# A change to a kernel

A Trainium2 kernel in Tile. Each change is traced through the code before it is run; then its result is given, and at the end why.

## The inputs

From the reference program:

~~~python
D_MODEL = 1024
BATCH = 1
SEQ = 512
DEPTH = 2
GRID_W = 64
CTX_LEN = 256
HEAD_DIM = 64
GROUP_WIDTH = D_MODEL // 4
D_MIX = 4 * GROUP_WIDTH
BLOCK = 128
WINDOW = 128
A_HEADS = GROUP_WIDTH // HEAD_DIM
A_KV = A_HEADS // 2
B_HEADS = GROUP_WIDTH // HEAD_DIM
B_KV = B_HEADS // 2
C_HEADS = GROUP_WIDTH // HEAD_DIM
C_DK = HEAD_DIM
C_DV = HEAD_DIM
C_CHUNK = 128
M_HEADS = GROUP_WIDTH // HEAD_DIM
M_HEADDIM = HEAD_DIM
M_GROUPS = 2
M_DSTATE = 128
M_CONV = 3
M_CHUNK = 128
M_WIDTH = M_HEADS * M_HEADDIM
CONV_CH = M_WIDTH + 2 * M_GROUPS * M_DSTATE
D_FF = 4 * D_MODEL
ROPE_BASE = 10000.0
EPS = 1e-6
SPLIT_SIZES = (
    A_HEADS * HEAD_DIM, A_KV * HEAD_DIM, A_KV * HEAD_DIM,
    B_HEADS * HEAD_DIM, B_KV * HEAD_DIM, B_KV * HEAD_DIM,
    C_HEADS * C_DK, C_HEADS * C_DK, C_HEADS * C_DV, C_HEADS * C_DV,
    4 * C_HEADS,
    M_WIDTH, M_WIDTH, M_GROUPS * M_DSTATE, M_GROUPS * M_DSTATE,
    2 * M_HEADS,
)
N_IN = int(sum(SPLIT_SIZES))
~~~

The reference program's inputs, by name, type and shape:

~~~text
x: float32 [1, 512, 1024]
c: float32 [1, 1024]
ctx: float32 [1, 256, 1024]
c_ctx: float32 [1024]
w_ada: float32 [2, 1024, 6144]
b_ada: float32 [2, 6144]
g_norm1: float32 [2, 1024]
g_norm2: float32 [2, 1024]
w_in: float32 [2, 1024, 3096]
sink_a: float32 [2, 4]
g_q_b: float32 [2, 64]
g_k_b: float32 [2, 64]
b_igate: float32 [2, 2, 4]
b_fgate: float32 [2, 2, 4]
g_mlstm: float32 [2, 256]
conv_w: float32 [2, 3, 768]
conv_b: float32 [2, 768]
a_log: float32 [2, 2, 4]
dt_bias: float32 [2, 2, 4]
d_skip: float32 [2, 4]
g_ssm: float32 [2, 256]
w_out: float32 [2, 1024, 1024]
w_ff1: float32 [2, 1024, 4096]
w_ff2: float32 [2, 4096, 1024]
g_final: float32 [1024]
~~~

## The kernel

This version passes the check below. Parts that the changes do not touch are left out, as marked.

~~~python
from contextlib import ExitStack
import concourse.bass as bass
import concourse.tile as tile
from concourse import mybir
from concourse._compat import with_exitstack
F32 = mybir.dt.float32
F32R = mybir.dt.float32r
I32 = mybir.dt.int32
BF16 = mybir.dt.bfloat16
AF = mybir.ActivationFunctionType
ALU = mybir.AluOpType
AX = mybir.AxisListType
PSUM = bass.MemoryType.PSUM
DRAM = bass.MemoryType.DRAM
P = 128
NL = 512
NX = 256
NT = NX + NL
NJ = NT // P
DEPTH = 2
EPS = 1e-6
BIG = 1e30
LN2 = 0.6931471805599453
C_BADA, C_G1, C_G2, C_CW, C_CB, C_GM, C_GS, C_GB, C_GF = 0, 48, 56, 64, 82, 88, 90, 92, 94
NPC = 102
R_SINK, R_GATE, R_ALOG, R_DSK = 0, 4, 28, 36
NPR = 40
K_ID, K_LE, K_GE, K_HI = 0, 128, 256, 384
NCST = 386
G_CQ, G_CK, G_CO, G_DX, G_DB, G_DC, G_CV, G_AQ, G_ABK, G_BQ, G_ABV = range(11)
FILL_D = ((1.0, 0.75, 0.42, 1.0, 4.6), (0.24, 0.75, 1.15, 0.7, 5.2))
FILL_C = ((0.5, 0.75, 1.0, 2.0), (0.57, 0.75, 1.3, 3.2))
FILL_CB = ((2.3, 0.4, 2.0, 4.0, 2.72), (0.67, 0.34, 1.34, 4.0, 0.94))
FILL_A = ((2.94, 4.67), (5.1, 7.62))
ORDERS = ([0, 1, 2, 3, 4, 5], [1, 0, 5, 4, 3, 2])
@with_exitstack
def tile_hybrid_backbone(ctx, tc, xin, cin, wada, wopen, win0, win, wout, wf1, wf2, pcol, prow, cst, rope, out):
    nc = tc.nc
    V, S, G, TE, SY = nc.vector, nc.scalar, nc.gpsimd, nc.tensor, nc.sync
    sb = ctx.enter_context(tc.tile_pool(name="sb", bufs=1))
    ps = ctx.enter_context(tc.tile_pool(name="ps", bufs=1, space=PSUM))
    dr = ctx.enter_context(tc.tile_pool(name="dr", bufs=1, space=DRAM))
    cnt = [0]
    def T(shape, dt=F32, tag=None, bufs=1, name=None):
        cnt[0] += 1
        nm = f"{name or tag}_{cnt[0]}"
        return sb.tile(list(shape), dt, tag=tag or nm, bufs=bufs, name=nm)
    slots = [0]
    def k6(role, shape, dt=F32, name="k6"):
        return T(shape, dt, f"k6_{slots[0][role]}", 1, name)
    def k3(shape, dt=F32R, name="k3"):
        return T(shape, dt, "k3", 16, name)
    def k4(shape, dt=F32, name="k4"):
        return T(shape, dt, "k4", 4, name)
    def ta(shape, dt=F32, name="ta"):
        return T(shape, dt, "ta", 5, name)
    def tf(shape, dt=F32, name="tf"):
        return T(shape, dt, "tf", 3, name)
    def th_(shape, dt=F32, name="th"):
        return T(shape, dt, "th", 4, name)
    def sm(shape, tag, dt=F32, bufs=1):
        return T(shape, dt, "s_" + tag, bufs, tag)
    def pt(shape, tag, bufs):
        cnt[0] += 1
        return ps.tile(list(shape), F32, tag=tag, bufs=bufs, name=f"{tag}_{cnt[0]}")
    def bulk(shape=(P, 512)):
        return pt(shape, "bulk", 2)
    def mx(shape=(P, 512)):
        return pt(shape, "mx", 2)
    def s2():
        return pt((P, 2, 512), "s2", 2)
    def mm(o, l, r, start=True, stop=True):
        return TE.matmul(o, lhsT=l, rhs=r, start=start, stop=stop)
    def act(o, i, f, bias=None, scale=1.0, accum=None):
        kw = {}
        if bias is not None:
            kw["bias"] = bias
        if accum is not None:
            kw["accum_out"] = accum
        return S.activation(o, i, f, scale=scale, **kw)
    def tt(o, a, b, op):
        return V.tensor_tensor(o, a, b, op)
    def ts(o, a, s1, s2_, op0, op1=None):
        if op1 is None:
            return V.tensor_scalar(o, a, s1, None, op0)
        return V.tensor_scalar(o, a, s1, s2_, op0, op1)
    def stt(o, a, s, b, op0, op1):
        return V.scalar_tensor_tensor(o, a, s, b, op0, op1)
    def bc(ap, shape, axis=-1):
        return ap.unsqueeze(len(ap.shape) if axis == -1 else axis).to_broadcast(list(shape))
    cs = T((P, NCST), name="cst")
    cc = sm((P, 8, 2), "cc")
# ... lines 93 to 96 left out
    def load_row(l):
        SY.dma_start(prs[l], prow[l:l + 1, :].to_broadcast([P, NPR]))
    for q in range(4):
        SY.dma_start(xr[q], xin[:, 2 * q:2 * q + 2, :])
# ... lines 101 to 103 left out
    SY.dma_start(pcs[0], pcol[0])
    ident = cs[:, K_ID:K_ID + P]
    ones = T((P, 1), name="ones")
    G.memset(ones, 1.0)
    onesb = T((P, 1), BF16, name="onesb")
    G.memset(onesb, 1.0)
    zer = T((P, 1), name="zer")
    G.memset(zer, 0.0)
# ... lines 112 to 121 left out
    stt(sil, sth, 1.0, sil, ALU.add, ALU.mult)
    V.tensor_copy(idb, ident)
    ts(mkp, cs[:, K_LE:K_LE + P], BIG, -BIG, ALU.mult, ALU.add)
    ts(mkn, cs[:, K_GE:K_GE + P], BIG, -BIG, ALU.mult, ALU.add)
    last_dma = [None]
    def wload(srcs):
        res = []
        for src in srcs:
            _, nk, n = src.shape
            per = 4 if n <= P else 2
            step = per if n <= 256 else 1
            for k in range(0, nk, per):
                h = T((P, per, n), F32R, "wh", 6)
                lo = T((P, per, n), F32R, "wl", 6)
                for q in range(0, per, step):
                    raw = T((P, step, n), F32, "wraw", 4)
                    last_dma[0] = SY.dma_start(raw, src[:, k + q:k + q + step, :]).ins
                    hv, lv = h[:, q:q + step], lo[:, q:q + step]
                    act(hv, raw, AF.Copy)
                    tt(lv, raw, hv.bitcast(F32), ALU.subtract)
                res += [(h[:, q, :], lo[:, q, :]) for q in range(per)]
        return res
    def rsq(out_, src, scale, eps):
        n = src.shape[1]
        v = sm((P, 24), "rv")[:, 0:n]
        y = sm((P, 24), "ry")[:, 0:n]
        w = sm((P, 24), "rw")[:, 0:n]
        ts(v, src, scale, eps, ALU.mult, ALU.add)
        ts(y.bitcast(I32), v.bitcast(I32), -0.5, float(0x5F3759DF), ALU.mult, ALU.add)
        tt(w, y, y, ALU.mult)
        tt(w, w, v, ALU.mult)
        stt(w, w, -10.0 / 3.0, w, ALU.add, ALU.mult)
        stt(y, w, 5.0, y, ALU.add, ALU.mult)
        tt(w, y, y, ALU.mult)
        stt(w, w, -0.5 * 0.375 ** 3, v, ALU.mult, ALU.mult)
        stt(out_, w, 1.5 * 0.375, y, ALU.add, ALU.mult)
    LAT = slice(NX, NT)
    CTX = slice(0, NX)
    MAPS = (tuple(range(12)), (7, 1, 5, 3, 9, 2, 6, 10, 8, 4, 0, 11))
    XOUT_ROLES = (3, 4, 0, 11)
    slots[0] = MAPS[0]
    raw_roles = [0, 1, 2, 4, 5, 6, 7, 8]
    def ada_rows(o, k, w):
        for g in range(4):
            i, m = g % 2, g // 2
            mm(o[32 * g:32 * g + 32, :], silw[:, 2 * (k + i):2 * (k + i) + 32], w[:, i, m * P:(m + 1) * P], k == 0, k == 6)
    def ada_cols(l, cb, row, oc):
        TE.transpose(oc, row, ident)
        r = sm((P, 2, 2), "adr", bufs=2)
        V.tensor_reduce(r, oc.rearrange("p (m g i v) -> p v m g i", m=2, g=2, v=2)[:, :, :, :, 0], AX.X, ALU.add)
        tt(mods[l][:, :, 2 * cb:2 * cb + 2], r,
           pcs[l][:, C_BADA + 2 * cb:C_BADA + 2 * cb + 2].unsqueeze(1).to_broadcast([P, 2, 2]), ALU.add)
    def ada_load(i, cb):
        raws = []
        for kh in range(2):
            raws.append(k6(raw_roles[(2 * i + kh) % 8], (P, 4, 256), name="adaw"))
            SY.dma_start(raws[kh], wada[0, cb, kh])
        return raws
    def ada_first(raws, cb):
        pt_ = mx((P, 256))
        o, oc = pt_[:, 0:P], pt_[:, P:256]
        for kh in range(2):
            for k in range(0, 4, 2):
                ada_rows(o, 4 * kh + k, raws[kh][:, k:k + 2, :])
        row = T((P, P), F32, "adrow", 2)
        act(row, o, AF.Copy)
        ada_cols(0, cb, row, oc)
    ada0 = {"i": 8, "raws": None, "pend": None}
    def ada0_load():
        cb = ada0["i"]
        if cb < 24 and ada0["raws"] is None:
            ada0["raws"] = [T((P, 2, 256), F32, "ada", 4) for _ in range(4)]
            for q in range(4):
                SY.dma_start(ada0["raws"][q], wada[0, cb, q // 2][:, 2 * (q % 2):2 * (q % 2) + 2, :])
    def ada0_finish():
        if ada0["pend"] is not None:
            cb, row = ada0["pend"]
            ada_cols(0, cb, row, bulk((P, P)))
            ada0["pend"] = None
    def ada0_step():
        ada0_finish()
        cb = ada0["i"]
        if cb >= 24:
            return
        o = bulk((P, P))
        for q in range(4):
            ada_rows(o, 2 * q, ada0["raws"][q])
        row = T((P, P), F32, "adrow", 2)
        act(row, o, AF.Copy)
        ada0.update(i=cb + 1, raws=None, pend=(cb, row))
    ada_state = {"i": 0, "pend": None}
    def ada_finish():
# ... lines 214 to 219 left out
        for v in range(nv):
            for m in range(2):
                for t, part in enumerate(parts[v]):
                    mm(ap_[:, v, m:m + 1], part[:, m * P:(m + 1) * P], ones if nv == 2 else onesb, t == 0, t == len(parts[v]) - 1)
        for v in range(nv):
            tt(mods[1][:, v, 2 * cb:2 * cb + 2], ap_[:, v, :], pcs[1][:, C_BADA + 2 * cb:C_BADA + 2 * cb + 2], ALU.add)
    def ada_step():
# ... lines 227 to 231 left out
        with tc.high_priority(offset=-1000000):
            acc = k4((P, nv, 2, 256), name="acc")
            for q in range(4):
                w = ta((P, 2, 256), name="adar")
                SY.dma_start(w, wada[1, cb, q // 2][:, 2 * (q % 2):2 * (q % 2) + 2, :])
                for v in range(nv):
                    dst = acc[:, v] if q == 0 else ta((P, 2, 256), name="adap")
                    for r in range(2):
                        act(dst[:, r, :], w[:, r, :], AF.Copy, scale=sil[:, 2 * q + r, v:v + 1])
# ... lines 241 to 254 left out
    def feat(W, m, acts, sl, tile=bulk):
        o = tile((P, sl.stop - sl.start))
        ms = slice(m * P, (m + 1) * P)
        n = len(W)
        for k in range(n):
            h, lo = W[k]
            ah, al = acts[k]
            mm(o, h[:, ms], ah[:, sl], k == 0, False)
            mm(o, h[:, ms], al[:, sl], False, False)
            mm(o, lo[:, ms], ah[:, sl], False, k == n - 1)
        return o
    def tok_group(W, j, acts, n):
        o = bulk((P, n))
        js = slice(j * P, (j + 1) * P)
        for k in range(8):
            h, lo = W[k]
            ah, al = acts[k]
            mm(o, ah[:, js], h, k == 0, False)
            mm(o, ah[:, js], lo, False, False)
            mm(o, al[:, js], h, False, k == 7)
        return o
    def split_act(src, h, lo, sl):
        act(h[:, sl], src, AF.Copy)
        tt(lo[:, sl], src, h[:, sl].bitcast(F32), ALU.subtract)
    class Rms:
        def __init__(self, n, group=8, eng=V, tile=tf, late=False):
            self.n, self.nj, self.i, self.group, self.eng, self.tile, self.late = n, n // P, 0, group, eng, tile, late
            self.col, self.parts = None, []
        def add(self, x):
            q = self.tile((P, self.n), name="sq")
            act(q, x, AF.Square)
            if self.i % self.group == 0:
                self.part = q
            else:
                self.eng.tensor_tensor(self.part, self.part, q, ALU.add)
            self.i += 1
            if self.i % self.group == 0 or self.i == 8:
                self.parts.append(self.part)
                if not self.late:
                    self.sums()
        def sums(self):
            for part in self.parts:
                first, last = self.col is None, self.i == 8 and part is self.parts[-1]
                if first:
                    self.col = mx((P, self.nj))
                for i in range(self.nj):
                    mm(self.col[:, i:i + 1], part[:, i * P:(i + 1) * P], ones, first and i == 0, last and i == self.nj - 1)
            self.parts = []
        def row(self):
            self.sums()
            r = sm((P, 4), "rc", bufs=2)[:, 0:self.nj]
            rsq(r, self.col, 1.0 / 1024.0, EPS)
            row = mx((P, self.n))
            for i in range(self.nj):
                mm(row[:, i * P:(i + 1) * P], r[:, i:i + 1].to_broadcast([P, P]), ident)
            return row
    def norm_scale(l, v, g0, sc0, cs_=slice(0, 8)):
        s = sm((P, 8), "sc", bufs=4)
        stt(s[:, cs_], mods[l][:, v, sc0 + cs_.start:sc0 + cs_.stop], 1.0, pcs[l][:, g0 + cs_.start:g0 + cs_.stop], ALU.add, ALU.mult)
        return s
    def norm_chunk(xv, sl, s, sh, row, h, lo, pool=False):
        t = ta((P, sl.stop - sl.start), name="xn")
        stt(t, xv, s, row, ALU.mult, ALU.mult)
        if pool:
            act(t, t, AF.Identity, bias=sh)
            act(h[:, sl], t, AF.Copy)
            G.tensor_tensor(lo[:, sl], t, h[:, sl].bitcast(F32), ALU.subtract)
            return
        act(h[:, sl], t, AF.Identity, bias=sh)
        stt(lo[:, sl], t, sh, h[:, sl].bitcast(F32), ALU.add, ALU.subtract)
    class Stream:
        def __init__(self):
            self.gen, self.credit, self.total = None, 0.0, 0.0
        def start(self, granules, total):
            assert self.gen is None
            self.gen, self.credit, self.total, self.gate = self._run(granules), 0.0, total, None
        def _run(self, granules):
            nxt = granules[0][0]()
            for i, (_, groups, *gate) in enumerate(granules):
                W = nxt
                if i + 1 < len(granules):
                    nxt = granules[i + 1][0]()
                if gate:
                    yield gate[0]
                for g in groups:
                    yield from g(W)
        def fill(self, t):
            self.credit += t
            self.total -= t
            while self.credit > 0 and self.gen is not None:
                if self.gate is not None and not self.gate():
                    return
                self.gate = None
# ... lines 348 to 358 left out
        def flush(self):
            self.fill(1e9)
            assert self.gen is None
# ... lines 362 to 364 left out
    def g_feat(m, acts, sl, evac):
        def run(W):
# ... lines 367 to 370 left out
            for k in range(len(W)):
                if todo is not None and k == len(W) // 2:
                    todo()
                h, lo = W[k]
# ... lines 375 to 390 left out
                mm(o, ah[:, js], h, k == 0, False)
                mm(o, ah[:, js], lo, False, False)
                mm(o, al[:, js], h, False, k == 7)
                if k < 7:
                    yield n / 800.0
            evac(o)
            yield n / 800.0
        return run
    def g_do(f, t=0.05):
        def run(W):
            f()
            yield t
        return run
    xspill = dr.tile([P, 8, NL], F32, name="xspill")
    def new_h():
        return [(k3((P, NT), name="h"), k3((P, NT), name="hl")) for _ in range(8)]
    def norm1(st, sl, v):
        row = st.row()
        s = norm_scale(1, v, C_G1, 8)
        for c in range(8):
            norm_chunk(xr[c // 2][:, c % 2, sl], sl, s[:, c:c + 1], mods[1][:, v, c:c + 1], row, *hs[c], pool=c % 2 == 0)
    def norm_out(st, sl, last):
        row = st.row()
        r = T((P, 2, 256), F32, "ada", 4, "fr")[:, 0, :]
        act(r, row, AF.Copy)
        for q in range(4):
            t = ta((P, 2, 256), name="fin")
            for m in range(2):
                if last and (q, m) not in ((1, 1), (2, 1), (3, 1)):
                    tt(t[:, m, :], xr[q][:, m, sl], row, ALU.mult)
                else:
                    G.tensor_tensor(t[:, m, :], xr[q][:, m, sl], r, ALU.mult)
            SY.dma_start(out[:, 2 * q:2 * q + 2, sl.start - NX:sl.stop - NX], t)
    nst = {}
    for l in range(DEPTH):
        slots[0] = MAPS[l]
        need = l < DEPTH - 1
        pc_, pr_, md = pcs[l], prs[l], mods[l]
        first_tok = [2, 3, 4, 5, 0, 1]
        out_tok = first_tok if need else list(range(2, 6))
        segs_out = [LAT, CTX] if need else [LAT]
        def snake(segs):
            return [(0, sl) for sl in segs] + [(1, sl) for sl in segs[::-1]]
        if l == 0:
            raws0 = [ada_load(i, (4, 0)[i]) for i in range(2)]
            W0 = wload([wopen[i, 0] for i in range(2)])
            col = mx((P, NJ))
            for q in range(4):
                sq = [k3((P, NT), F32, name="sq") for _ in range(2)]
                for i in range(2):
                    act(sq[i], xr[q][:, i, :], AF.Square)
                for sl in (LAT, CTX):
                    tt(sq[0][:, sl], sq[0][:, sl], sq[1][:, sl], ALU.add)
                    for j in range(sl.start // P, sl.stop // P):
                        mm(col[:, j:j + 1], sq[0][:, j * P:(j + 1) * P], ones, q == 0 and j == 2, q == 3 and j == 1)
            rj = sm((P, NJ), "rj")
            rsq(rj, col, 1.0 / 1024.0, EPS)
            prow_ = s2()
            for j in first_tok:
                i = (j - 2) % NJ
                mm(prow_[:, i // 4, (i % 4) * P:(i % 4 + 1) * P], rj[:, j:j + 1].to_broadcast([P, P]), ident)
            rowx = k4((P, NT), name="rowx")
            rows = [rowx[:, LAT], rowx[:, CTX]]
            prows = [prow_[:, 0, :], prow_[:, 1, 0:NX]]
            hs = new_h()
            pav, pf = [s2(), bulk()], [s2(), bulk()]
            def cond(q, raws=None):
                for i in range(2):
                    cb = (4 + q, q)[i]
                    ada_first(raws[i] if raws else ada_load(2 * q + i, cb), cb)
            cond(0, raws0)
            for l_ in range(DEPTH):
                load_row(l_)
            SY.dma_start(pcs[1], pcol[1])
            def stage(q, sl):
                i = 0 if sl is LAT else 1
                s = norm_scale(l, i, C_G1, 8, slice(2 * q, 2 * q + 2))
                for c in (2 * q, 2 * q + 1):
                    norm_chunk(xr[c // 2][:, c % 2, sl], sl, s[:, c:c + 1], md[:, i, c:c + 1], (rows if q else prows)[i], *hs[c], pool=c % 2 == 1)
                if q == 0:
                    act(rows[i], prows[i], AF.Copy)
            for q in range(4):
                for sl in (LAT, CTX):
                    stage(q, sl)
                W = wload([wopen[i, q] for i in range(2)]) if q else W0
                WT, WF = W[:2], W[2:]
                if q < 3:
                    cond(q + 1)
                else:
                    ada0_load()
                for k in (2 * q, 2 * q + 1):
                    ah, al = hs[k]
                    h, lo = WT[k % 2]
                    for j in first_tok:
                        o = pav[0][:, (j - 2) // 2, 256 * (j % 2):256 * (j % 2) + 256] if j >= 2 else pav[1][:, 256 * j:256 * j + 256]
                        js = slice(j * P, (j + 1) * P)
                        mm(o, ah[:, js], h, k == 0 and j % 2 == 0, False)
                        mm(o, ah[:, js], lo, False, False)
                        mm(o, al[:, js], h, False, k == 7 and j % 2 == 1)
                    h, lo = WF[k % 2]
                    for m in range(2):
                        ms = slice(m * P, (m + 1) * P)
                        parts = [(pf[0][:, m, :], LAT, k == 0, k == 7),
                                 (pf[1][:, 256 * m:256 * m + 256], CTX, k == 0 and m == 0, k == 7 and m == 1)]
                        for o, sl, first, _ in parts:
                            mm(o, h[:, ms], ah[:, sl], first, False)
                            mm(o, h[:, ms], al[:, sl], False, False)
                        for o, sl, _, last in parts:
                            mm(o, lo[:, ms], ah[:, sl], False, last)
        def granule(g, m=None):
            ms = slice(0, 256) if m is None else slice(m * P, (m + 1) * P)
            return wload([win[l, g, kh][:, :, ms] for kh in range(2)])
        def rotate(pp, g, a, rp):
            qs = tf((P, NL), name="qs")
            for b in range(4):
                o_ = slice(32 * b, 32 * b + 32)
                i_ = slice(32 * (b ^ 1), 32 * (b ^ 1) + 32)
# ... lines 508 to 515 left out
        def put_q(src, eo, sl):
            E, O = eo[0][:, sl], eo[1][:, sl]
            act(E[0:64], src[0:64], AF.Copy)
            act(O[64:128], src[64:128], AF.Copy)
            tt(E[64:128], src[0:64], E[0:64].bitcast(F32), ALU.subtract)
            tt(O[0:64], src[64:128], O[64:128].bitcast(F32), ALU.subtract)
        def put_k(src, khl_, sl):
            for b in range(2):
                own = slice(64 * b, 64 * b + 64)
                oth = slice(64 - 64 * b, 128 - 64 * b)
                H, L = khl_[b][:, 0, sl], khl_[b][:, 1, sl]
                act(H[own], src[own], AF.Copy)
                tt(L[own], src[own], H[own].bitcast(F32), ALU.subtract)
                V.tensor_copy(H[oth], H[own].bitcast(F32))
                act(L[oth], L[own].bitcast(F32), AF.Copy)
        def load_rope():
            rp = k4((P, 2, NL), name="rope")
            SY.dma_start(rp, rope)
            return rp
# ... lines 535 to 539 left out
        def attend_s(a, kv, j):
# ... lines 541 to 546 left out
            else:
                band = [b for b in (j - 1, j, j + 1) if 2 <= b < NJ]
            nk = NX + P * len(band)
            blocks = [0, 1] + band
            b0 = band[0] * P if band else NX
            half = nk // 2 if nk > 512 else nk
            nb = nk // half
# ... lines 554 to 557 left out
            for e in range(2):
                sp = s2()
                q = eo[e][:, js]
                for b in range(nb):
                    segs = []
                    lo_, hi_ = b * half, (b + 1) * half
                    if lo_ < NX:
                        segs.append((0, lo_, min(hi_, NX) - lo_))
                    if hi_ > NX:
                        s0 = max(lo_, NX)
                        segs.append((s0 - lo_, b0 + s0 - NX, hi_ - s0))
                    if len(segs) == 2 and segs[1][1] == segs[0][1] + segs[0][2]:
                        segs = [(0, segs[0][1], segs[0][2] + segs[1][2])]
                    mms = []
# ... lines 572 to 574 left out
                    if a == "A":
                        for i, bl in enumerate(blocks):
                            if bl >= 2 and bl != j:
                                mk = mkp if bl < j else mkn
                                k0, k1 = i * P, (i + 1) * P
# ... lines 580 to 586 left out
                hd = 2 * kv + e
                V.tensor_reduce(me, sv, AX.XY, ALU.max)
                if a == "A":
                    ts(me, me, -0.125, nsk[:, hd:hd + 1], ALU.mult, ALU.min)
# ... lines 591 to 601 left out
            R = th_((P, P), name="R")
            V.tensor_copy(R.rearrange("p (e v) -> p e v", e=2), bc(den, (P, 2, 64)))
            return a, kv, j, blocks, Ps, R
        def attend_v(st, yt, mid, f):
            a, kv, j, blocks, Ps, R = st
            js = slice(j * P, (j + 1) * P)
            pv = mx((P, 512))
            nblk = len(blocks)
            def pv_round(i0, n2, pth, ptl):
                for i in range(n2):
                    bl = blocks[i0 + i]
                    mm(pv[:, 0:256], VS[a][:, kv, bl, :], pth[:, i, :], i0 + i == 0, False)
                    mm(pv[:, 0:256], VS[a][:, kv, bl, :], ptl[:, i, :], False, i0 + i == nblk - 1)
            prev = None
            for i0 in range(0, nblk, 2):
                n2 = min(2, nblk - i0)
                tp = mx((P, n2, 2, P))
                for i in range(n2):
                    for e in range(2):
                        TE.transpose(tp[:, i, e, :], Ps[e][:, (i0 + i) * P:(i0 + i + 1) * P], ident)
                ptl = ta((P, n2, 256), F32R, name="ptl")
                pth = ta((P, n2, 256), F32R, name="pth")
                tpf = tp.rearrange("p i e q -> p i (e q)")
                act(pth, tpf, AF.Copy)
# ... lines 626 to 633 left out
            pv_round(*prev)
            TE.transpose(pv[:, 256:384], R, ident)
            tm = th_((P, P), name="tm")
            act(tm[0:64], pv[64:128, 0:P], AF.Copy)
# ... lines 638 to 648 left out
                def mid():
                    if i + 1 < len(units):
                        cur[0] = attend_s(a, *units[i + 1])
# ... lines 652 to 656 left out
        VS = {a: k6(r, (P, 2, NJ, P), F32R, name="VS") for a, r in (("A", 4), ("B", 5))}
# ... lines 658 to 661 left out
        def q_a(m, sl, pp):
            put_q(rotate(pp, None, tf((P, NL), name="ra"), rp) if sl is LAT else pp, eos["A", m], sl)
        def v_ab(o, j0, n):
            ov = o.rearrange("p (j a b v) -> p a b j v", a=2, b=2, v=64)
            for ai, a in enumerate("AB"):
                act(VS[a][:, :, j0:j0 + n, 0:64], ov[:, ai], AF.Copy)
                tt(VS[a][:, :, j0:j0 + n, 64:128], ov[:, ai], VS[a][:, :, j0:j0 + n, 0:64].bitcast(F32), ALU.subtract)
        if l == 0:
            xr = None
            W = wload([win[l, G_AQ, kh][:, :, P:256] for kh in range(2)])
            v_ab(pav[1], 0, 2)
            put_k(pf[1][:, 0:256], khl["A"], CTX)
            q_a(0, CTX, pf[1][:, 256:512])
            put_k(rotate(pf[0][:, 0, :], None, tf((P, NL), name="ra"), rp), khl["A"], LAT)
            q_a(0, LAT, pf[0][:, 1, :])
            for i in range(2):
                v_ab(pav[0][:, i, :], 2 + 2 * i, 2)
            for sl in segs_out:
                q_a(1, sl, feat(W, 0, hs, sl, mx))
            ada0_step()
        else:
            W = granule(G_ABV)
            WK = granule(G_ABK, 0)
            pav = s2()
            for k in range(8):
                ah, al = hs[k]
                h, lo = W[k]
                for j in range(2, NJ):
                    o = pav[:, (j - 2) // 2, 256 * (j % 2):256 * (j % 2) + 256]
                    js = slice(j * P, (j + 1) * P)
                    mm(o, ah[:, js], h, k == 0 and j % 2 == 0, False)
                    mm(o, ah[:, js], lo, False, False)
                    mm(o, al[:, js], h, False, k == 7 and j % 2 == 1)
            norm1(nst[0], CTX, 1)
            for q in range(4):
                SY.dma_start(xspill[:, 2 * q:2 * q + 2, :], xr[q][:, :, LAT])
            xr = None
            put_k(rotate(feat(WK, 0, hs, LAT), None, tf((P, NL), name="ra"), rp), khl["A"], LAT)
            for i in range(2):
                v_ab(pav[:, i, :], 2 + 2 * i, 2)
            for j in range(2):
                v_ab(tok_group(W, j, hs, 256), j, 1)
            put_k(feat(WK, 0, hs, CTX), khl["A"], CTX)
            W = granule(G_AQ)
            for m in range(2):
                q_a(m, LAT, feat(W, m, hs, LAT))
        GT = sm((P, NJ, 24), "GT")
# ... lines 709 to 715 left out
        drows = dr.tile([P, P], F32, name="drows", tag="drows", bufs=2)
        drv = drows.rearrange("(q r) t -> q (r t)", r=32)
        dt = u
        def gates():
            X = th_((P, NJ, 16), name="X")
# ... lines 721 to 738 left out
            ts(X[:, :, 0:8], u[:, :, 0:8], -1.0, None, ALU.mult)
            stt(X[:, :, 8:16], u[:, :, 8:16], -1.0, an.unsqueeze(1).to_broadcast([P, NJ, 8]), ALU.mult, ALU.mult)
            ln, d_ = u[:, :, 0:8], e[:, :, 0:8]
            ts(d_, u[:, :, 8:16], 1e-30, None, ALU.max)
# ... lines 743 to 750 left out
            mm(cp[:, 48:96], cs[:, K_GE:K_GE + P], X[:, :, 1::2])
            mm(cp[:, 96:192], ones.to_broadcast([P, P]), X)
            for d in range(2):
                V.tensor_copy(cum[:, :, d::2], cp[:, d * 48:(d + 1) * 48].rearrange("p (j c) -> p j c", j=NJ))
            V.tensor_copy(tot, cp[:, 96:192].rearrange("p (j c) -> p j c", j=NJ))
            tt(aS, GT[:, :, 0:8], cum[:, :, 0:8], ALU.subtract)
            R = th_((P, P), name="R")
# ... lines 758 to 762 left out
            rt = bulk((P, P))
            TE.transpose(rt, R, ident)
            RS = th_((P, P), name="RS")
            V.tensor_copy(RS, rt)
            V.tensor_tensor_scan(RS[0:24, :], zer[0:24].to_broadcast([24, P]), rt[0:24, :], -BIG, op0=ALU.add, op1=ALU.max)
            V.tensor_tensor_scan(RS[32:56, ::-1], zer[32:56].to_broadcast([24, P]), rt[32:56, ::-1], -BIG, op0=ALU.add, op1=ALU.max)
            yield
            me_ps = bulk((P, 48))
            mm(me_ps[:, 0:24], RS[:, 127:128].to_broadcast([P, P]), cs[:, K_ID:K_ID + 24])
            mm(me_ps[:, 24:48], RS[:, 0:1].to_broadcast([P, P]), cs[:, K_ID + 32:K_ID + 56])
            ME = sm((P, NJ, 8), "ME")
            for d in range(2):
# ... lines 775 to 785 left out
            MR = th_((P, 64), name="MR")
# ... lines 787 to 790 left out
            mr_ps = bulk((64, P))
            TE.transpose(mr_ps, MR, ident)
            tt(RS[0:64], RS[0:64], mr_ps, ALU.max)
            SY.dma_start(drows, RS)
            yield
            mt_ps = bulk((P, P))
            TE.transpose(mt_ps, RS, ident)
            tt(E4[:, 0], aS, Mm, ALU.subtract)
            tt(E4[:, 1], mp, Mm, ALU.subtract)
# ... lines 800 to 837 left out
        def ev_z(j):
            def run(o):
                if zs_[0] is None:
                    zs_[0] = k6(1, (P, NJ, 256), name="zs")
                tt(GT[:, j, :], o[:, 0:24], pr_[:, R_GATE:R_GATE + 24], ALU.add)
                if j in out_tok:
                    th = tf((P, 256), name="thz")
                    act(th, o[:, 24:280], AF.Tanh, scale=0.5)
                    stt(zs_[0][:, j, :], th, 1.0, o[:, 24:280], ALU.add, ALU.mult)
            return run
        def ev_conv(i, m, sl):
            def run(pp):
                if fD[i] is None:
                    fD[i] = k6((2, 9, 10)[i], (P, 2, NT), name="fD")
                c, n = 2 * i + m, sl.stop - sl.start
                uu = fD[i][:, m, sl]
                act(uu, pp, AF.Identity, scale=cwh[:, 6 + c:7 + c], bias=cwh[:, 18 + c:19 + c])
                stt(uu[:, 1:n], pp[:, 0:n - 1], cwh[:, c:c + 1], uu[:, 1:n], ALU.mult, ALU.add)
                stt(uu[:, 0:n - 1], pp[:, 1:n], cwh[:, 12 + c:13 + c], uu[:, 0:n - 1], ALU.mult, ALU.add)
                th = tf((P, n), name="thd")
                act(th, uu, AF.Tanh)
                stt(uu, th, 1.0, uu, ALU.add, ALU.mult)
            return run
        grs = [(lambda: wload([win0[l]]),
                spread([g_tok(j, hs, 280, ev_z(j)) for j in first_tok] + [gstep], 2))]
        for i, g in enumerate((G_DX, G_DB, G_DC)):
            gs = []
            od = snake([LAT, CTX] if need or i < 2 else [LAT])
            gs = [g_feat(m, hs, sl, ev_conv(i, m, sl)) for m, sl in od]
            gs = gs[:len(od) // 2] + [gstep] + gs[len(od) // 2:] + [gstep]
# ... lines 868 to 877 left out
        def ev_v(j):
            def run(o):
                if "v1" not in kv_t:
                    kv_t["v1"] = k6(0, (P, NJ, 4, 65), name="v1")
                    G.memset(kv_t["v1"][:, :, :, 64:65], 1.0)
                act(kv_t["v1"][:, j, :, 0:64], o.rearrange("p (h v) -> p h v", v=64), AF.Copy)
            return run
        def ev_c(name, role, m, sl, scale):
            def run(o):
                if name not in kv_t:
                    kv_t[name] = k6(role, (P, 2, NT), name=name)
                act(kv_t[name][:, m, sl], o, AF.Copy, scale=scale)
            return run
        grs = [(lambda: granule(G_CV), spread([g_tok(j, hs, 256, ev_v(j)) for j in first_tok], 1)),
               (lambda: granule(G_CK), spread([g_feat(m, hs, sl, ev_c("kT", 2, m, sl, 1.0)) for m, sl in snake([LAT, CTX])], 1)),
               (lambda: granule(G_CQ), spread([g_feat(m, hs, sl, ev_c("qT", 6, m, sl, 0.125)) for m, sl in snake(segs_out)], 1))]
        stream.start(grs, 6 * t_tok + 2 * (t_lat + t_ctx) + 2 * (t_lat + (t_ctx if need else 0)) + 3 * t_ada)
# ... lines 895 to 898 left out
        for j in range(NJ):
            for src, dst, e in ((fX, xtok, 0), (fB, btok, 1)):
                xp = mx((P, 256))
                for m in range(2):
                    TE.transpose(xp[:, m * P:(m + 1) * P], src[:, m, j * P:(j + 1) * P], ident)
                if e:
                    act(dst[:, j, :], xp, AF.Copy)
# ... lines 906 to 911 left out
        for st in range(5):
            hp = mx((P, 2, 256))
            for d in range(2):
                j = ORDERS[d][st]
                xw = ta((P, 4, 64), name="xw")
                tt(xw, xtok[:, j, :].rearrange("p (h v) -> p h v", v=64), bc(D3[:, 1, j, d::2], (P, 4, 64)), ALU.mult)
                xwf = xw.rearrange("p h v -> p (h v)")
# ... lines 919 to 928 left out
        def d_raw(j):
            js = slice(j * P, (j + 1) * P)
            raw = mx((P, 2, P))
            for g in range(2):
                mm(raw[:, g, :], fB[:, g, js], fC[:, g, js])
            return raw
        raws = [d_raw(out_tok[0])]
        for ji, j in enumerate(out_tok):
            js = slice(j * P, (j + 1) * P)
            raw = raws[ji]
            CB = k4((P, 2, 4, P), name="CB")
            SY.dma_start(CB.rearrange("p d h t -> p d (h t)"),
                         drv[2:4, j * 512:(j + 1) * 512].unsqueeze(0).to_broadcast([P, 2, 512]))
            G.affine_select(out=CB[:, 0], in_=CB[:, 0], pattern=[[0, 4], [1, P]], compare_op=ALU.is_ge, fill=-BIG, base=0, channel_multiplier=-1)
            G.affine_select(out=CB[:, 1], in_=CB[:, 1], pattern=[[0, 4], [-1, P]], compare_op=ALU.is_ge, fill=-BIG, base=0, channel_multiplier=1)
# ... lines 944 to 946 left out
            W_ = ta((P, 4, P), name="W")
            tt(W_, CB[:, 0], CB[:, 1], ALU.add)
            Wg = W_.rearrange("p (g h) t -> p g h t", g=2)
            tt(Wg, Wg, raw.unsqueeze(2).to_broadcast([P, 2, 2, P]), ALU.mult)
            fill(wa * fD_)
            if ji + 1 < nout:
                raws.append(d_raw(out_tok[ji + 1]))
            o2 = s2()
            for d in range(2):
                for g in range(2):
                    mm(o2[:, 0, d * 256 + g * P:d * 256 + (g + 1) * P], fC[:, g, js], hst[d][:, j, g * P:(g + 1) * P])
            fill(wb * fD_)
            for h in range(4):
                mm(o2[:, 1, h * 64:(h + 1) * 64], W_[:, h, :], xtok[:, j, h * 64:(h + 1) * 64])
            yi = ta((P, 2, 4, 64), name="yi")
            tt(yi, o2[:, 0, :].rearrange("p (d h v) -> p d h v", d=2, h=4),
               bc(D3[:, 0, j].rearrange("p (h d) -> p d h", d=2), (P, 2, 4, 64)), ALU.mult)
            ysk = ta((P, 256), name="ysk")
            yif = yi.rearrange("p d h v -> p d (h v)")
            G.tensor_tensor(ysk.rearrange("p (h v) -> p h v", v=64), xtok[:, j, :].rearrange("p (h v) -> p h v", v=64),
# ... lines 967 to 971 left out
            act(ysk, zs[:, j, :], AF.Square, accum=ssD[:, j:j + 1])
        rsq(ssD[:, tsl], ssD[:, tsl], 1.0 / 256.0, 4.0 * EPS)
        fill(wc * fD_)
        yD = k6(4, (P, 2, NT), name="yD")
        for j in out_tok:
            js = slice(j * P, (j + 1) * P)
            act(zs[:, j, :], zs[:, j, :], AF.Copy, scale=ssD[:, j:j + 1])
            yp = mx((P, 256))
            for m in range(2):
                TE.transpose(yp[:, m * P:(m + 1) * P], zs[:, j, m * P:(m + 1) * P], ident)
            for m in range(2):
                act(yD[:, m, js], yp[:, m * P:(m + 1) * P], AF.Copy, scale=pc_[:, C_GS + m:C_GS + m + 1])
# ... lines 984 to 989 left out
        def ev_o(j):
            return lambda o: act(tho[:, j, :], o, AF.Tanh, scale=0.5)
        def norm_b(dst, sl, g, sqs):
            def run(pp):
                sq = tf((P, sl.stop - sl.start), name="bsq")
                act(sq, pp, AF.Square)
                if sl is LAT:
                    rotate(pp, g, dst, rp)
                else:
                    act(dst, pp, AF.Copy, scale=g)
                sqs.append(sq)
            return run
        kcs = {n: sm((P, NJ, 2), "kc" + n) for n in ("k", "q0", "q1")}
        def col_b(n, sl, sqs):
            def run():
                sq = sqs.pop(0)
                nj, j0 = (sl.stop - sl.start) // P, sl.start // P
                kc = bulk((P, nj, 2))
                for i in range(nj):
                    mm(kc[:, i, :], sq[:, i * P:(i + 1) * P], cs[:, K_HI:K_HI + 2])
                V.tensor_copy(kcs[n][:, j0:j0 + nj, :], kc)
            return run
        def rsq_b(n, j0=0):
            def run():
                v = kcs[n][:, j0:NJ, :].rearrange("p j h -> p (j h)")
                rsq(v, v, 1.0 / 64.0, EPS)
                if n != "k":
                    m = int(n[1])
                    ts(rq[:, j0:NJ, 2 * m:2 * m + 2], kcs[n][:, j0:NJ, :], 0.125, None, ALU.mult)
            return run
        def apply_k(sl):
            def run():
                n = sl.stop - sl.start
                nj, j0 = n // P, sl.start // P
                R = tf((P, nj, P), name="kR")
                V.tensor_copy(R.rearrange("p j (h v) -> p (j h) v", v=64),
                              bc(kcs["k"][:, j0:j0 + nj, :].rearrange("p j h -> p (j h)"), (P, 2 * nj, 64)))
                kw = bulk((P, n))
                for i in range(nj):
                    TE.transpose(kw[:, i * P:(i + 1) * P], R[:, i, :], ident)
                tt(kB[:, sl], kB[:, sl], kw, ALU.mult)
            return run
        sqk, sqq = [], []
        jq = 0 if need else 2
        segs_q = (LAT, CTX) if need else (LAT,)
        grs = [(lambda: granule(G_CO), spread([g_tok(j, hs, 256, ev_o(j)) for j in out_tok], 1))]
        def later(*fs):
            return g_do(lambda: mids.append(lambda: [f() for f in fs]), 0.4 * len(fs))
        gs = [g_feat(0, hs, sl, norm_b(kB[:, sl], sl, gb[:, 1:2], sqk)) for sl in (LAT, CTX)]
        grs.append((lambda: granule(G_ABK, 1), spread(gs, 1)))
        def gq(m, sl):
            return g_feat(m, hs, sl, norm_b(qB[:, m, sl], sl, gb[:, 0:1], sqq))
        def cq(m):
            return later(*[col_b(f"q{m}", sl, sqq) for sl in segs_q], rsq_b(f"q{m}", jq))
        gs = [later(*[col_b("k", sl, sqk) for sl in (LAT, CTX)], rsq_b("k")), gq(0, LAT)]
        gs += [gq(0, CTX)] if need else []
        gs += [cq(0), g_do(apply_k(LAT), 0.5), g_do(apply_k(CTX), 0.5), gq(1, LAT)]
        gs += [gq(1, CTX)] if need else []
        gs += [cq(1)]
        grs.append((lambda: granule(G_BQ), spread(gs, 1)))
# ... lines 1050 to 1053 left out
        for j in range(NJ):
            kp = mx((P, 256))
            for m in range(2):
                TE.transpose(kp[:, m * P:(m + 1) * P], kT[:, m, j * P:(j + 1) * P], ident)
            act(ktok[:, j, :], kp, AF.Copy)
            fill(wt * fC_)
        SC = k6(10, (P, 2, NJ, 2, 65), name="SC")
        for d in range(2):
            G.memset(SC[:, d, ORDERS[d][0]], 0.0)
        for st in range(5):
            kv_ = mx((P, 2, 2, 65))
            vws = []
            for d in range(2):
                j = ORDERS[d][st]
                vw = ta((P, 4, 65), name="vw")
                tt(vw, v1[:, j], bc(E4[:, 0, j, d::2], (P, 4, 65)), ALU.mult)
                vws.append(vw)
# ... lines 1071 to 1083 left out
        def c_raw(j):
            js = slice(j * P, (j + 1) * P)
            raw = s2()
            for q in range(2):
                for e in range(2):
                    er = slice(64 * e, 64 * e + 64)
                    mm(raw[:, e, q * P:(q + 1) * P], kT[er, q, js], qT[er, q, js])
            return raw
        asl = slice(0 if need else NX, NT)
        HALVES = [slice(NX, NX + 256), slice(NX + 256, NT)]
        ys = [None] * 8
        def split_y(i, src):
            hh, ll = k3((P, NT), name="yh"), k3((P, NT), name="yl")
            split_act(src[:, asl], hh, ll, asl)
            ys[i] = (hh, ll)
        xr = []
        def load_x():
            q = len(xr)
            xr.append(k6(XOUT_ROLES[q], (P, 2, NT), name="x"))
            if l == 0:
                SY.dma_start(xr[q], xin[:, 2 * q:2 * q + 2, :])
            else:
                SY.dma_start(xr[q][:, :, LAT], xspill[:, 2 * q:2 * q + 2, :])
        def add_res(pp, sl, c, gi):
            xv = xr[c // 2][:, c % 2, sl]
            stt(xv, pp, md[:, 0 if sl.start >= NX else 1, gi + c:gi + c + 1], xv, ALU.mult, ALU.add)
        def ev_res(sl, c, gi):
            return lambda o: add_res(o, sl, c, gi)
        NE = NX + 2
# ... lines 1113 to 1132 left out
        def load_b(cb):
            W = wload([wout[l, cb, 1][:, 2:4]])
            late.append((W, cb))
            return W
        def g_last(m, i, cb):
            def evac(o):
                add_res(o, fsegs[i][0], 2 * cb + m, 16)
                x_chunk(i, 2 * cb + m)
            return lambda W: g_feat(m, [(yS[k][:, 0, :], yS[k][:, 1, :]) for k in range(2)], fsegs[i][0], evac)(W)
# ... lines 1142 to 1157 left out
        def c_norm(js_):
            t4 = slice(4 * js_[0], 4 * js_[-1] + 4)
            rsq(ssC[:, t4], ssC[:, t4], 1.0 / 64.0, EPS)
        def c_fin(j):
            js = slice(j * P, (j + 1) * P)
            yn = tho[:, j, :].rearrange("p (h v) -> p h v", v=64)
            G.tensor_tensor(yn, yn, bc(ssC[:, 4 * j:4 * j + 4], (P, 4, 64)), ALU.mult)
            yp = mx((P, 256))
            for m in range(2):
                TE.transpose(yp[:, m * P:(m + 1) * P], tho[:, j, m * P:(m + 1) * P], ident)
            for m in range(2):
                act(yC[:, m, js], yp[:, m * P:(m + 1) * P], AF.Copy, scale=gmh[:, m:m + 1])
        for ji, j in enumerate(out_tok):
# ... lines 1171 to 1177 left out
            MB = k4((P, 2, 4, P), name="MB")
# ... lines 1179 to 1228 left out
        for sl in (LAT, CTX):
# ... lines 1230 to 1249 left out
        def split_b(m, sl):
            if m not in yS:
                yS[m] = k6((7, 1)[m], (P, 2, NT), F32R, name="yS")
            split_act(yB[:, m, sl], yS[m][:, 0, :], yS[m][:, 1, :], sl)
        def done_b(kv, j):
            if j % 2 == 1:
                split_b(kv, slice((j - 1) * P, (j + 1) * P))
            if kv == 1 and j == (5 if need else 3):
                ready.add("B")
# ... lines 1259 to 1265 left out
        def put_row(i):
            sl = fsegs[i][0]
            row = rms[i].row()
            if need or i == 0:
                rowt.append(tf((P, sl.stop - sl.start if need else NL), name="row"))
            act(rowt[-1] if need else rowt[0][:, i * 256:i * 256 + 256], row, AF.Copy)
# ... lines 1272 to 1278 left out
        AT_ROLES = ((9, 2, 6, 10), (8, 7, 1, 5))
        psegs = [(0, slice(NE, NE + NL)), (1, slice(0, NE))] if need else [(0, slice(0, NE)), (1, slice(NE, NE + 256))]
        def whole():
            for c in range(8):
                t = T((P, NL), F32, "ada", 4, "xn") if c % 2 == 0 else ta((P, NL), name="xn")
                nrm.append(t)
                G.tensor_tensor(t, xr[c // 2][:, c % 2, LAT], rowt[0], ALU.mult)
                act(t, t, AF.Identity, scale=sc2[0][:, c:c + 1], bias=md[:, 0, 24 + c:25 + c])
                put_whole(c, 1)
        def put_whole(c, i):
            dst = slice(NE + 256 * i, NE + 256 * i + 256)
            split_act(nrm[c][:, 256 * i:256 * i + 256], h2[c][0][:, dst], h2[c][1][:, dst], slice(0, 256))
        nrm = []
        def ffn1(b):
# ... lines 1293 to 1295 left out
            for cb in range(2):
                W = wload([wf1[l, 2 * b + cb, kh] for kh in range(2)])
# ... lines 1298 to 1342 left out
        def ahead():
            nonlocal hs
            if l == 0:
                hs = new_h()
                norm1(nst[LAT.start], LAT, 0)
            else:
                norm_out(nst[HALVES[0].start], HALVES[0], False)
        def ffn2(b, at):
# ... lines 1351 to 1373 left out
            for cb in range(4):
                W = wload([wf2[l, b, cb]])
# ... lines 1376 to 1402 left out
_INS = ["xin", "cin", "wada", "wopen", "win0", "win", "wout", "wf1", "wf2", "pcol", "prow", "cst", "rope"]
_OUTS = [((128, 8, 512), "float32")]
def _arrange(inputs):
# ... lines 1406 to 1408 left out
    def feat(t):
        return t.T.reshape(8, 128, -1).transpose(1, 0, 2)
    r["xin"] = np.concatenate([feat(a["ctx"][0]), feat(a["x"][0])], axis=2)
    r["cin"] = np.stack([a["c"][0].reshape(8, 128).T, a["c_ctx"].reshape(8, 128).T], axis=2)
    def blocks(w, n):
        d, k, m = w.shape
        return w.reshape(d, k // 512, 4, 128, m // n, n).transpose(0, 4, 1, 3, 2, 5)
# ... lines 1416 to 1422 left out
    def heads(start, n):
        return np.concatenate([start + 64 * h + perm for h in range(n)])
    def run(start, n):
        return np.arange(start, start + n)
    def hd(start):
        return [start + d * 4 + h for h in range(4) for d in range(2)]
# ... lines 1429 to 1444 left out
    def cols(v):
        return v.reshape(-1, 128).T
    pc, pr = [], []
    for l in range(depth):
        gb = [np.tile(a[n][l][p], 2)[:, None] for n in ("g_q_b", "g_k_b") for p in (perm,)]
# ... lines 1450 to 1471 left out
def kernel(**inputs):
# ... lines 1473 to 1478 left out
    for name in _INS:
        v = laid[name]
        arrays[f"in_{name}_dram"] = v
        args.append(nc.dram_tensor(f"in_{name}_dram", v.shape, mybir.dt.from_np(v.dtype), kind="ExternalInput").ap())
    for i, (shape, dtype) in enumerate(_OUTS):
        args.append(nc.dram_tensor(f"out_{i}_dram", shape, mybir.dt.from_np(_np.dtype(dtype)), kind="ExternalOutput").ap())
# ... lines 1485 to 1490 left out
~~~

## The check

Each version is built for the chip and then run in the instruction-level simulator with its race detector on. The run must end, and the outputs must be finite and agree with the reference within bounds. A version can fail by a data race, a semaphore race, a deadlock, NaN or inf, wrong values, a read of memory that it has not written, or a refusal by the build. The simulator fills memory that was never written with NaN and refuses most reads of bytes that still belong to an earlier tile. Tile gives a tile its slot at its first write; tiles of one tag take their slots in the order in which the code first writes them, while other ready work may be reordered; a deadlock over slots is found when the kernel is built.

## Change 1, to the kernel above

~~~diff
--- before.py
+++ after.py
@@ -433,22 +433,28 @@
             return [(0, sl) for sl in segs] + [(1, sl) for sl in segs[::-1]]
         if l == 0:
             raws0 = [ada_load(i, (4, 0)[i]) for i in range(2)]
-            W0 = wload([wopen[i, 0] for i in range(2)])
-            col = mx((P, NJ))
+            ssq = mx()
+            ssr = ta((P, NL), name="ssr")
+            G.memset(ssr[64:P, NX:NL], 0.0)
             for q in range(4):
                 sq = [k3((P, NT), F32, name="sq") for _ in range(2)]
                 for i in range(2):
                     act(sq[i], xr[q][:, i, :], AF.Square)
-                for sl in (LAT, CTX):
-                    tt(sq[0][:, sl], sq[0][:, sl], sq[1][:, sl], ALU.add)
-                    for j in range(sl.start // P, sl.stop // P):
-                        mm(col[:, j:j + 1], sq[0][:, j * P:(j + 1) * P], ones, q == 0 and j == 2, q == 3 and j == 1)
-            rj = sm((P, NJ), "rj")
-            rsq(rj, col, 1.0 / 1024.0, EPS)
+                for i in range(2):
+                    for g, sl in ((i, LAT), (2 + i, CTX)):
+                        mm(ssq[32 * g:32 * g + 32, 0:sl.stop - sl.start], ones.to_broadcast([P, 32]), sq[i][:, sl], q == 0, q == 3)
+            act(ssr[0:64], ssq[0:64], AF.Copy)
+            act(ssr[64:P, 0:NX], ssq[64:P, 0:NX], AF.Copy)
+            sst = mx()
+            for b in range(4):
+                TE.transpose(sst[:, b * P:(b + 1) * P], ssr[:, b * P:(b + 1) * P], ident)
+            rj = sm((P, 2, 4), "rj")
+            V.tensor_reduce(rj, sst.rearrange("p (b s i w) -> p s b i w", b=4, s=2, i=2)[:, :, :, :, 0], AX.X, ALU.add)
+            rjf = rj.rearrange("p s b -> p (s b)")[:, 0:6]
+            rsq(rjf, rjf, 1.0 / 1024.0, EPS)
             prow_ = s2()
-            for j in first_tok:
-                i = (j - 2) % NJ
-                mm(prow_[:, i // 4, (i % 4) * P:(i % 4 + 1) * P], rj[:, j:j + 1].to_broadcast([P, P]), ident)
+            for j in range(NJ):
+                mm(prow_[:, j // 4, (j % 4) * P:(j % 4 + 1) * P], rjf[:, j:j + 1].to_broadcast([P, P]), ident)
             rowx = k4((P, NT), name="rowx")
             rows = [rowx[:, LAT], rowx[:, CTX]]
             prows = [prow_[:, 0, :], prow_[:, 1, 0:NX]]
@@ -459,6 +465,7 @@
                     cb = (4 + q, q)[i]
                     ada_first(raws[i] if raws else ada_load(2 * q + i, cb), cb)
             cond(0, raws0)
+            W0 = wload([wopen[i, 0] for i in range(2)])
             for l_ in range(DEPTH):
                 load_row(l_)
             SY.dma_start(pcs[1], pcol[1])
~~~

### Trace

1. The diff, hunk by hunk.
 - Hunk 1a: `W0 = wload(...)` leaves its place before the statistics (tags wh, wl, wraw).
 - Hunk 1b: `col` (mx, 6 columns) becomes `ssq = mx()`, one full bank. A new `ssr = ta((P, NL))` takes a slot of tag ta (5 slots), and GpSimd zeroes `ssr[64:P, NX:NL]`.
 - Hunk 1c: the VectorE add of the two squares and the 1-column matmuls go. Sixteen matmuls with a 32-wide stationary of ones write the quadrants of `ssq`.
 - Hunk 1d: two ScalarE copies fill `ssr`, four transposes fill `sst` (mx), and a reduce fills `rj` (P, 2, 4). `rsq` runs in place on `rjf`, six columns.
 - Hunk 1e: the `prow_` loop runs j = 0..5 over `rjf` with destination index j.
 - Hunk 2: `W0` is loaded after `cond(0, raws0)`.

2. The new matmuls. For i=0 the pairs are g=0 with LAT and g=2 with CTX; for i=1 they are g=1 with LAT and g=3 with CTX. Outputs are partitions 0-31 and 32-63 with 512 columns, and 64-95 and 96-127 with 256 columns. The stationary is [128, 32] with step 0, the moving operand is `sq[i][:, 256:768]` or `[:, 0:256]`, both fp32 in SBUF. 512 fp32 columns are one 2 KiB bank, within the limit. K is 128, so there are only column tiles and no row tiles; the output start partitions 0, 32, 64, 96 are legal column positions.

3. Does one group's start clear another's partial sums? The Trainium skill's page on PSUM states that a first matmul clears the written bits over the whole bank, but only in the quadrants that it writes. Each g owns one quadrant. On trip q=0 each g starts exactly once; on q=1 and q=2 they accumulate; on q=3 each g stops once. Four groups, four quadrants: no clearing across them. The sum per token covers q = 0..3 in each quadrant and i in two quadrants, 8 channel blocks in all, provided that the two quadrants are added later.

4. Is every byte of `ssr` written before the transposes read it? `act(ssr[0:64], ssq[0:64], AF.Copy)` covers partitions 0-63, columns 0-511. `act(ssr[64:P, 0:NX], ssq[64:P, 0:NX], AF.Copy)` covers 64-127, columns 0-255. `G.memset(ssr[64:P, NX:NL], 0.0)` covers 64-127, columns 256-511. The three rectangles tile the 128 by 512 area without overlap. `ssq[64:P, 256:512]` is never written, but no line reads it. GpSimd touches SBUF only.

5. Same-bank access: ScalarE reads `ssq` while TensorE might still write the CTX quadrants on q=3. Different quadrants of one bank do not collide by the PSUM page, and the dependency of the second copy on the g=2 and g=3 matmuls is by overlapping tile bytes, which Tile turns into a wait. The first copy overlaps the last g=0 and g=1 matmuls likewise. Ordered.

6. Layout after the transposes. `sst[p, 128b + c] = ssr[c, 128b + p]`. The view "p (b s i w)" with b=4, s=2, i=2 gives w=32, so c = 64s + 32i + w. With w=0: s=0 reads rows 0 and 32, the two LAT quadrants; s=1 reads rows 64 and 96, the two CTX quadrants. The reduce over i gives `rj[p, s, b]`. The view has three free dims (steps 64, 128, 32), the output (P, 2, 4) matches, and there is one PSUM input to VectorE. Four fp32 transposes of 128 columns fill 512 columns, one bank; each may clear the bits, but none accumulates, so earlier data stays.

7. Could the zero columns reach the reciprocal root? `rj` flattened is LAT blocks 0-3, CTX blocks 0-1, then two zeros. `[:, 0:6]` drops exactly the zeros. `rsq(rjf, rjf, ...)` reads `src` only in its first line, into `v`, and writes `out_` in the last; `n = src.shape[1]` is 6, under the 24 of its scratch. In-place use is therefore harmless.

8. The new column order. Before, token block j went to place (j-2) % 6: blocks 2..5 to 0..3, blocks 0, 1 to 4, 5. Now `rjf` is already in that order and destination j is the same index. For j=0: `prow_[:, 0, 0:128]`, first LAT block. For j=3: `prow_[:, 0, 384:512]`. For j=5: `prow_[:, 1, 128:256]`, last CTX block. `prows = [prow_[:, 0, :], prow_[:, 1, 0:NX]]` agrees. The removed `rj[:, j:j + 1]` has no other printed reader.

9. Can mx slots lock? The order of first writes is `ssq`, `sst`, then the two `ada_first` tiles of `cond(0)`. `ssq` is released after two ScalarE copies that need only the matmuls and a free `ssr`; `sst` needs its own second slot and `ident`. The third tile waits on the `ssq` copies, the fourth on the reduce of `sst`. None of these waits on `cond`. No cycle. The s2 order (`prow_`, `pav[0]`, `pf[0]`) is untouched; `prow_` is released in `stage(0, ...)`, before the third tile's first write.

10. The ta slot. `ssr` is first written by the memset and last read by the fourth transpose. In the printed order the next ta users are the `norm_chunk` tiles, four other slots remain, and `ssr` depends on none of them. Its 2 KiB equals `ta((P, 2, 256))`, so the tag does not grow. `rj` grows from 24 to 32 bytes.

11. The sq tiles. Eight k3 tiles stay as before, and the 16 k3 tiles of `new_h` reuse slots only after the matmuls that read them. With the VectorE write into `sq[0]` removed, each matmul now reads what ScalarE's Square wrote, a tracked cross-engine dependency.

12. The moved `W0`. Its readers are `W = ... if q else W0` in the q loop, which follows the new place. `cond(0, raws0)` issues no DMA and reads only `raws0`, loaded earlier. On SyncE the DMA order is still `raws0`, `W0`, then the prow rows. With `W[:2]` and `W[2:]`, each source gives two k rows, hence two wh, two wl and two wraw slots out of 6, 6 and 4. `last_dma[0]` is set later than before, and further wloads overwrite it anyway.

13. Precision: the sum is fp32 in PSUM, two quadrants added in fp32 on VectorE, then the same `rsq`. Only the order of additions changes.

14. Weighing: no fault was met. The riskiest access is the transpose's read of the lower right corner of `ssr`, which the memset of `ssr[64:P, NX:NL]` closes; the next is the quadrant accumulation in one bank, closed by one start per quadrant. The forecast is that the version passes.

Verdict before the run: it passes the check (chance of passing: 92 in 100).

### Result

The version passed the check. It also gave the right result on a Trainium2 chip.

## Why change 1 passed

A near version produced NaN or inf:

~~~text
NonfiniteError: sq_34_124 has 121 nan elements, 0.18463134765625%
~~~

From that version to this one:

~~~diff
--- before.py
+++ after.py
@@ -434,23 +434,26 @@
         if l == 0:
             raws0 = [ada_load(i, (4, 0)[i]) for i in range(2)]
-            W0 = wload([wopen[i, 0] for i in range(2)])
-            col = mx((P, NJ))
-            junk = s2()
+            ssq = mx()
+            ssr = ta((P, NL), name="ssr")
+            G.memset(ssr[64:P, NX:NL], 0.0)
             for q in range(4):
                 sq = [k3((P, NT), F32, name="sq") for _ in range(2)]
                 for i in range(2):
                     act(sq[i], xr[q][:, i, :], AF.Square)
-                for sl in (LAT, CTX):
-                    tt(sq[0][:, sl], sq[0][:, sl], sq[1][:, sl], ALU.add)
-                    for j in range(sl.start // P, sl.stop // P):
-                        mm(col[:, j:j + 1], sq[0][:, j * P:(j + 1) * P], ones, q == 0 and j == 2, q == 3 and j == 1)
-                for i in range(4):
-                    mm(junk[:, i % 2, :], onesb.to_broadcast([P, P]), sq[1].bitcast(BF16)[:, 0:NL])
-            rj = sm((P, NJ), "rj")
-            rsq(rj, col, 1.0 / 1024.0, EPS)
+                for i in range(2):
+                    for g, sl in ((i, LAT), (2 + i, CTX)):
+                        mm(ssq[32 * g:32 * g + 32, 0:sl.stop - sl.start], ones.to_broadcast([P, 32]), sq[i][:, sl], q == 0, q == 3)
+            act(ssr[0:64], ssq[0:64], AF.Copy)
+            act(ssr[64:P, 0:NX], ssq[64:P, 0:NX], AF.Copy)
+            sst = mx()
+            for b in range(4):
+                TE.transpose(sst[:, b * P:(b + 1) * P], ssr[:, b * P:(b + 1) * P], ident)
+            rj = sm((P, 2, 4), "rj")
+            V.tensor_reduce(rj, sst.rearrange("p (b s i w) -> p s b i w", b=4, s=2, i=2)[:, :, :, :, 0], AX.X, ALU.add)
+            rjf = rj.rearrange("p s b -> p (s b)")[:, 0:6]
+            rsq(rjf, rjf, 1.0 / 1024.0, EPS)
             prow_ = s2()
-            for j in first_tok:
-                i = (j - 2) % NJ
-                mm(prow_[:, i // 4, (i % 4) * P:(i % 4 + 1) * P], rj[:, j:j + 1].to_broadcast([P, P]), ident)
+            for j in range(NJ):
+                mm(prow_[:, j // 4, (j % 4) * P:(j % 4 + 1) * P], rjf[:, j:j + 1].to_broadcast([P, P]), ident)
             rowx = k4((P, NT), name="rowx")
             rows = [rowx[:, LAT], rowx[:, CTX]]
@@ -463,4 +466,5 @@
                     ada_first(raws[i] if raws else ada_load(2 * q + i, cb), cb)
             cond(0, raws0)
+            W0 = wload([wopen[i, 0] for i in range(2)])
             for l_ in range(DEPTH):
                 load_row(l_)
~~~

The riskiest new access is four sums sharing one bank. `mm(ssq[32 * g:32 * g + 32, ...], ..., q == 0, q == 3)` gives each sum its own 32-partition quadrant and one start. The skill's PSUM page limits what that start clears to the quadrants written. `G.memset(ssr[64:P, NX:NL], 0.0)` fills the corner that the transposes would otherwise read unwritten.

The near version did not test these lines. Its message names an `sq` tile; 121 elements at 0.18463134765625% make 65536 in all, which is 128 × 512. That is the shape of `sq[1].bitcast(BF16)[:, 0:NL]`, the moving operand of `mm(junk[:, i % 2, :], ...)`.

The squares are finite fp32, but read as bf16 each low half is an arbitrary 16-bit pattern. Of 65536 elements, 32768 are low halves; about one in 256 has an all-ones exponent, near 128, of which about 127 would be NaN. 121 fits.

The deciding rule follows from the message: the simulator rejects NaN in a matmul's operand as it is read, although no printed line reads `junk`. The passing version has no such view: its matmuls take `sq[i][:, sl]` as fp32, as written by `act(sq[i], xr[q][:, i, :], AF.Square)`.

The trace in hindsight. The forecast was right. Steps 3 and 4 decided it: one start per quadrant, and `ssr` fully written. Step 2's reading of `sq[i]` as fp32 closes the near version's fault, though the trace did not raise it.
Step 5, "is by overlapping tile bytes": Tile orders two engines on one PSUM bank of a tile by bank, so the first copy waits for the CTX matmuls too.
Step 11, "the 16 k3 tiles of `new_h` reuse slots": k3 has 16 slots and the squares use eight, so only eight of the 16 must reuse one.
Step 12, "reads only `raws0`": `cond` also reads `silw` through `ada_rows`, and `ident` and `pcs[l]` through `ada_cols`. None of these errors affects the result.
To carry over. When a change adds or removes matmuls over existing tiles, check the dtype each operand is read as: fp32 data viewed as bf16 can contain NaN patterns, and the simulator rejects them even where the result is unused. For sums open at once in a PSUM bank, check one start per quadrant.
